# A change to a kernel

A Trainium2 kernel in raw Bass. Each change is traced through the code before it is run; then its result is given, and at the end why.

## The inputs

From the reference program:

~~~python
D_MODEL = 1024
BATCH = 1
SEQ = 1024
DEPTH = 1
D_MIX = D_MODEL
ROPE_THETA = 500000.0
Q_BLOCK = 128
NSA_HEADS = 8
NSA_KV_GROUPS = 2
NSA_HPG = NSA_HEADS // NSA_KV_GROUPS
NSA_HEAD_DIM = 64
NSA_ROPE_DIM = NSA_HEAD_DIM // 4
CMP_BLOCK = 32
CMP_STRIDE = 16
CMP_HIDDEN = 4 * NSA_HEAD_DIM
SLC_BLOCK = 64
SLC_TOPK = 16
WINDOW = 512
FORCE_SCORE = 1e9
MLA_HEADS = 8
MLA_NOPE_DIM = 64
MLA_ROPE_DIM = 32
MLA_V_DIM = 64
MLA_Q_RANK = 384
MLA_KV_RANK = 256
D_FF = 2816
ALPHA = (2.0 * DEPTH) ** 0.25
BETA = (8.0 * DEPTH) ** -0.25
N_MOD = 9
EPS = 1e-5
NSA_Q = NSA_HEADS * NSA_HEAD_DIM
NSA_KV = NSA_KV_GROUPS * NSA_HEAD_DIM
NSA_GATE = 3 * NSA_HEADS
IN_SIZES = [NSA_Q] + [NSA_KV] * 6 + [NSA_GATE, MLA_Q_RANK, MLA_KV_RANK, MLA_ROPE_DIM]
D_IN = sum(IN_SIZES)
kernel_name = "hymba_nsa_mla_macaron_deepnorm_adaln"
_drawn_inputs = setup_inputs
def setup_inputs(seed: int = 0) -> dict:
    key = jax.random.key(seed)
    ks = jax.random.split(key, 24)
    n = lambda k, shape, s: jax.random.normal(k, shape, jnp.float32) * s
    L = DEPTH
    return {
        "x": n(ks[0], (BATCH, SEQ, D_MODEL), 1.0),
        "c": n(ks[1], (BATCH, D_MODEL), 1.0),
        "w_ada": n(ks[2], (L, D_MODEL, N_MOD * D_MODEL), 0.25 * D_MODEL ** -0.5),
        "b_ada": n(ks[3], (L, N_MOD * D_MODEL), 0.01),
        "ln_g": 1.0 + n(ks[4], (L, 3, D_MODEL), 0.02),
        "ln_b": n(ks[5], (L, 3, D_MODEL), 0.02),
        "ffn1_wg": n(ks[6], (L, D_MODEL, D_FF), D_MODEL ** -0.5),
        "ffn1_wu": n(ks[7], (L, D_MODEL, D_FF), D_MODEL ** -0.5),
        "ffn1_wd": n(ks[8], (L, D_FF, D_MODEL), BETA * D_FF ** -0.5),
        "w_in": n(ks[9], (L, D_MODEL, D_IN), D_MODEL ** -0.5),
        "cmp_k_pos": n(ks[10], (L, CMP_BLOCK, NSA_HEAD_DIM), 0.02),
        "cmp_k_w1": n(ks[11], (L, CMP_BLOCK * NSA_HEAD_DIM, CMP_HIDDEN), (CMP_BLOCK * NSA_HEAD_DIM) ** -0.5),
        "cmp_k_w2": n(ks[12], (L, CMP_HIDDEN, NSA_HEAD_DIM), CMP_HIDDEN ** -0.5),
        "cmp_v_pos": n(ks[13], (L, CMP_BLOCK, NSA_HEAD_DIM), 0.02),
        "cmp_v_w1": n(ks[14], (L, CMP_BLOCK * NSA_HEAD_DIM, CMP_HIDDEN), (CMP_BLOCK * NSA_HEAD_DIM) ** -0.5),
        "cmp_v_w2": n(ks[15], (L, CMP_HIDDEN, NSA_HEAD_DIM), CMP_HIDDEN ** -0.5),
        "mla_q_norm": 1.0 + n(ks[16], (L, MLA_Q_RANK), 0.02),
        "mla_kv_norm": 1.0 + n(ks[17], (L, MLA_KV_RANK), 0.02),
        "mla_w_uq": n(ks[18], (L, MLA_Q_RANK, MLA_HEADS * (MLA_NOPE_DIM + MLA_ROPE_DIM)), MLA_Q_RANK ** -0.5),
        "mla_w_ukv": n(ks[19], (L, MLA_KV_RANK, MLA_HEADS * (MLA_NOPE_DIM + MLA_V_DIM)), MLA_KV_RANK ** -0.5),
        "w_out": n(ks[20], (L, D_MIX, D_MODEL), BETA * D_MIX ** -0.5),
        "ffn2_wg": n(ks[21], (L, D_MODEL, D_FF), D_MODEL ** -0.5),
        "ffn2_wu": n(ks[22], (L, D_MODEL, D_FF), D_MODEL ** -0.5),
        "ffn2_wd": n(ks[23], (L, D_FF, D_MODEL), BETA * D_FF ** -0.5),
    }
def setup_inputs(seed=0):
    import zlib
    import numpy as np
    out = dict(_drawn_inputs(seed))
    spreads = {}
    factors = {'b_ada': 7.767,
     'cmp_k_pos': 50.813,
     'cmp_k_w1': 3.713,
     'cmp_k_w2': 3.694,
     'cmp_v_pos': 64.0,
     'mla_q_norm': 8.0,
     'mla_kv_norm': 8.0}
    for name, (base, spread) in spreads.items():
        noise = np.random.default_rng([zlib.crc32(name.encode()), seed]).standard_normal(out[name].shape)
        drawn = base * np.exp(spread * noise) if base else spread * noise
        out[name] = __import__('jax').numpy.asarray(drawn.astype(out[name].dtype))
    for name, factor in factors.items():
        out[name] = (out[name] * factor).astype(out[name].dtype)
    return out
~~~

## The kernel

This version passes the check below. Parts that the changes do not touch are left out, as marked.

~~~python
from contextlib import ExitStack
import concourse.bass as bass
from concourse import mybir
F32 = mybir.dt.float32
F32R = mybir.dt.float32r
ALU = mybir.AluOpType
ACT = mybir.ActivationFunctionType
AX = mybir.AxisListType.X
P = 128
HALF = 512
T = 1024
D = 1024
TT = T // P
DC = D // P
D_FF = 2816
FC = D_FF // P
N_MOD = 9
EARLY = 2
# ... lines 19 to 21 left out
HD = 64
HEADS = 8
GROUPS = 2
HPG = HEADS // GROUPS
COL_Q = 0
# ... lines 27 to 36 left out
D_IN = COL_KR + ROPE_M
LATENTS = ((COL_CQ, Q_RANK), (COL_CKV, KV_RANK))
MD = HD + ROPE_M
COL_QM = HEADS * HD
LATENT_OUT = [COL_CQ + HALF] + [COL_QM + c * P for c in range(HEADS // 2 - 1)]
# ... lines 42 to 53 left out
class Scope:
    finished = []
    def __init__(self, nc, stage, side="left"):
        self.nc, self.stage, self.side, self.stack, self.sems = nc, stage, side, ExitStack(), []
    def __enter__(self):
        self.stack.__enter__()
        return self
    def __exit__(self, *a):
        Scope.finished += self.sems
        return self.stack.__exit__(*a)
    def sb(self, name, shape, dt=F32):
        return self.stack.enter_context(self.nc.sbuf_tensor(f"{self.stage}_{name}", shape, dt, side=self.side))
    def ps(self, name, shape):
        return self.stack.enter_context(self.nc.psum_tensor(f"{self.stage}_{name}", shape, F32))
    def sem(self, name):
        self.sems.append(self.nc.alloc_semaphore(f"{self.stage}_{name}"))
        return self.sems[-1]
    def block(self):
        return self.stack.enter_context(self.nc.Block())
def column_sums(pe, ones, part, vectors, cols, done):
    for at, n in enumerate(vectors):
# ... lines 75 to 78 left out
    for at, n in enumerate(vectors):
# ... lines 80 to 84 left out
    SLOTS = 4
    def __init__(self, s, banks, units, ident):
        self.banks, self.units, self.ident = banks, units, ident
# ... lines 88 to 95 left out
    def bank(self, m):
        return self.tp[:, m % self.banks, :]
    def pe(self, pe, m):
        if m >= self.banks:
            pe.wait_ge(self.bank_read, m - self.banks + 1)
        for i, tile in enumerate(self.units[m][0]):
            t = pe.transpose(self.bank(m)[:, i * P:(i + 1) * P], tile, self.ident[:, :])
        t.then_inc(self.turned, 1)
    def act(self, act, m):
        tiles, hi, lo, scale, shift = self.units[m]
# ... lines 106 to 120 left out
        tiles, hi, lo, scale, shift = self.units[m]
# ... lines 122 to 138 left out
    def __init__(self, s, norm_rows):
        self.norm_rows = norm_rows
        self.ticks = s.sem("ticks")
        if norm_rows is not None:
            self.gain, self.offset = s.sb("gain", [P, D]), s.sb("offset", [P, D])
            self.rows_in = s.sem("rows_in")
    def load(self, sp):
        if self.norm_rows is not None:
            for place, rows in zip((self.gain, self.offset), self.norm_rows):
                sp.dma_start(place[:, :], rows.to_broadcast([P, D])).then_inc(self.rows_in, 16)
# ... lines 149 to 160 left out
class Normalise:
    def __init__(self, s, x_sb, name=""):
        self.x_sb = x_sb
        self.stats = s.sb(name + "stats", [P, TT, 2, 6])
        self.mv = s.sb(name + "mv", [P, TT, 2])
# ... lines 166 to 169 left out
        self.eps_set, self.halved, self.known = s.sem(name + "eps_set"), s.sem(name + "halved"), s.sem(name + "known")
        self.rooted, self.inverted, self.factored = (s.sem(name + x) for x in ("rooted", "inverted", "factored"))
        self.normed = s.sem(name + "normed")
    def set_eps(self, dve):
        dve.memset(self.eps[:, :], EPS).then_inc(self.eps_set, 1)
    def begin(self, dve):
        self.set_eps(dve)
        self.statistics(dve, 0)
    def statistics(self, dve, i):
        for h in range(2):
            dve.bn_stats(self.stats[:, i, h, :], self.x_sb[:, i, h * HALF:(h + 1) * HALF]).then_inc(self.halved, 1)
        dve.wait_ge(self.halved, 2 * (i + 1))
        dve.bn_aggr(self.mv[:, i, :], self.stats[:, i, :, :].rearrange("p h s -> p (h s)")).then_inc(self.known, 1)
    def factor(self, dve, i):
        if i + 1 < TT:
            self.statistics(dve, i + 1)
        self.invert(dve, i)
    def invert(self, dve, i):
        dve.wait_ge(self.rooted, i + 1)
        dve.reciprocal(self.rstd[:, i:i + 1], self.std[:, i:i + 1]).then_inc(self.inverted, 1)
        dve.wait_ge(self.inverted, i + 1)
        dve.scalar_tensor_tensor(out=self.minus_mean[:, i:i + 1], in0=self.mv[:, i, 0:1], scalar=-1.0,
                                 in1=self.rstd[:, i:i + 1], op0=ALU.mult, op1=ALU.mult).then_inc(self.factored, 1)
    def root(self, act, i):
        if i == 0:
            act.wait_ge(self.eps_set, 1)
        act.wait_ge(self.known, i + 1)
        act.activation(self.std[:, i:i + 1], self.mv[:, i, 1:2], ACT.Sqrt, bias=self.eps[:, 0:1]).then_inc(self.rooted, 1)
    def apply(self, act, i):
        if i + 1 < TT:
            self.root(act, i + 1)
        self.normalise(act, i)
    def normalise(self, act, i):
        act.wait_ge(self.factored, i + 1)
        x = self.x_sb[:, i, :]
        act.activation(x, x, ACT.Identity, scale=self.rstd[:, i:i + 1], bias=self.minus_mean[:, i:i + 1]).then_inc(self.normed, 1)
KC = DC // 2
BLEND = ("a11", "s2", "s3", "s1", "a12", "a22", "s4")
WEIGHTS = ("b11", "t2", "t3", "t1", "b21", "t4", "b22")
PRODUCTS = tuple(zip(BLEND, WEIGHTS, (0, 1, 2, 3, 0, 2, 3), (False,) * 4 + (True,) * 3))
PAIRS = FC // 2
# ... lines 211 to 218 left out
AT = {step: n for n, step in enumerate(STEP)}
STEPS = len(STEP)
RING, SLOTS, LANES = 5, 7, 4
LAST_STEPS = range(STEPS - RING, STEPS)
SPLITS = tuple(2 if p in (P4, P3) else 1 for p, _ in STEP)
COPY_AT, PACE = 4, 7
# ... lines 225 to 235 left out
def landed(q):
    return sum(32 if step_of(at)[0] in (P1, P4, P2) else 16 for at in range(q % SLOTS, q + 1, SLOTS))
# ... lines 238 to 244 left out
TILES = {C22: (0, 1), P4: (0, 0), P2: (1, 0), P3: (1, 1)}
PLAIN = ("b11", "b12", "b21", "b22")
# ... lines 247 to 267 stand in the diff
        return self.early_ring[m % 4] if m < 2 * KC else self.late_ring[m % 2]
    def placed_by(self, m):
        return max(0, m - 3) if m < 2 * KC else max(2 * KC, m - 1)
# ... lines 271 to 282 left out
class SplitFfn:
    def __init__(self, nc, s, stage, wg, wu, wd, h_dram, ident, plan):
        self.nc, self.h_dram, self.ident, self.plan = nc, h_dram, ident, plan
        self.src = {"g": wg[0].rearrange("(c p) n -> p c n", p=P), "u": wu[0].rearrange("(c p) n -> p c n", p=P)}
# ... lines 287 to 296 stand in the diff
            self.u3 = a.sb("u3", [P, 2, HALF])
        with Scope(nc, stage + "B") as b:
# ... lines 299 to 306 left out
        with Scope(nc, stage + "R", side="right") as r:
# ... lines 308 to 311 left out
            self.pair = r.sb("pair", [P, PAIRS, D])
            self.u2_y = r.sb("u2_y", [P, 4, HALF])
            self.spare = r.sb("spare", [P, D])
            self.p7 = r.sb("p7", [P, 4, HALF])
        with Scope(nc, stage + "S", side="right") as r:
            self.a_hi, self.a_lo = {}, {}
            for name in ("a22", "s2", "s1", "s3", "a11", "s4", "a12"):
                self.a_hi[name] = r.sb(f"{name}_hi", [P, KC, HALF], F32R)
                self.a_lo[name] = r.sb(f"{name}_lo", [P, KC, HALF], F32R)
            self.a_hi["a21"], self.a_lo["a21"] = self.a_hi["s4"], self.a_lo["s4"]
        self.raw_in = {k: s.sem(f"raw_in_{k}") for k in "gu"}
        self.placed, self.turned = s.sem("placed"), s.sem("turned")
        self.a_rounded = {n: s.sem(f"{n}_rounded") for n in BLEND + ("a21",)}
        self.a_split = {n: s.sem(f"{n}_split") for n in BLEND + ("a21",)}
        self.s_made = {n: s.sem(f"{n}_made") for n in ("s1", "s2", "s3", "s4")}
        self.t_made, self.first_split = s.sem("t_made"), s.sem("first_split")
        self.rounded, self.split = s.sem("rounded"), s.sem("split")
        self.made, self.copied, self.mixed = s.sem("made"), s.sem("copied"), s.sem("mixed")
        self.silu_done, self.h_made, self.h_out = s.sem("silu_done"), s.sem("h_made"), s.sem("h_out")
        self.gate_in = s.sem("gate_in")
        self.slot_in = [s.sem(f"slot_in{m}") for m in range(SLOTS)]
# ... lines 333 to 336 left out
        self.taken, self.gated, self.drained = s.sem("taken"), s.sem("gated"), s.sem("drained")
        self.x_back = [s.sem(f"x_back{i}") for i in range(TT)]
# ... lines 339 to 347 left out
        last = 0
        for (g, w), at in SLOT.items():
# ... lines 350 to 359 left out
    def load(self, sp, f):
        for k in "gu":
            sp.dma_start(self.raw[k][:, :, :], self.src[k][:, :, f * P:(f + 1) * P]).then_inc(self.raw_in[k], 16)
# ... lines 363 to 370 left out
    def store_hidden(self, sp, f):
        if f:
            sp.wait_ge(self.h_out, 32 * f)
        places = ((1, self.u3[:, f % 2, :]), (0, self.c12[:, :]))
        for half, place in places if f > 1 else places[::-1]:
# ... lines 376 to 392 left out
    def round_plain(self, act, f, w):
        act.wait_ge(self.raw_in["ug"[w in ("b11", "b21")]], 16 * (f + 1))
        slot = SLOT[f, w]
        if self.slot_free(f, slot):
            act.wait_ge(self.made, self.slot_free(f, slot))
        act.activation(self.b_hi[slot][:, :], self.block_of(w), ACT.Copy).then_inc(self.rounded, 1)
# ... lines 399 to 408 left out
        at, k = divmod(m, KC)
# ... lines 410 to 416 left out
    def place(self, act, uf, m, scale, shift):
        at, k = divmod(m, KC)
        blk = self.plan.quarters[at]
        c = blk % 2 * KC + k
        act.wait_ge(self.turned, m + 1)
        act.activation(uf[:, blk, k, :], self.banks[:, self.plan.bank(m), :], ACT.Identity, scale=scale[:, c:c + 1],
                       bias=shift[:, c:c + 1]).then_inc(self.placed, 1)
# ... lines 424 to 448 left out
        pool.tensor_tensor(self.blend_place(uf, "s3", k), uf[:, 0, k, :], uf[:, 2, k, :], ALU.subtract).then_inc(self.s_made["s3"], 1)
# ... lines 450 to 453 left out
        dve.tensor_tensor(uf[:, 2, k, :], uf[:, 2, k, :], uf[:, 3, k, :], ALU.add).then_inc(self.s_made["s1"], 1)
# ... lines 455 to 457 left out
        dve.tensor_tensor(uf[:, 0, k, :], uf[:, 2, k, :], uf[:, 0, k, :], ALU.subtract).then_inc(self.s_made["s2"], 1)
# ... lines 459 to 461 left out
        eng.tensor_tensor(uf[:, 1, k, :], uf[:, 1, k, :], uf[:, 0, k, :], ALU.subtract).then_inc(self.s_made["s4"], 1)
# ... lines 463 to 467 left out
        a, _, bank, joins = next(p for p in PRODUCTS if p[1] == w)
# ... lines 469 to 495 left out
        bank, a, slot = 4 * f + PLACE[what], f"a{t + 1}{d + 1}", SLOT[f, w]
# ... lines 497 to 507 left out
    def open_products(self, pe, first, last):
        for f, what, d in self.plan.opening[first:last]:
            self.plain_product(pe, f, what, d)
# ... lines 511 to 516 left out
        bank = self.banks[:, 4 * (f % 2) + (1, 2, 3, 2, 3)[n], :]
# ... lines 518 to 558 left out
        out, gate = ((self.c12[:, :], self.silu_1[:, :]), (self.u3[:, f, :], self.c21[:, :]))[t]
        bank = self.banks[:, 4 * f + PLACE[f"u{t}"], :]
# ... lines 561 to 686 left out
        for at, part in enumerate(parts):
# ... lines 688 to 705 left out
        rows = slice(i * P, (i + 1) * P)
        for at, (h, w) in enumerate(((hi, hi), (hi, lo), (lo, hi))):
# ... lines 708 to 735 left out
        for at, p in COPIES:
# ... lines 737 to 750 left out
        bank = self.banks[:, 4 * QUAD[p] + i, :]
# ... lines 752 to 766 left out
        cols = slice(e * HALF, (e + 1) * HALF)
# ... lines 768 to 798 left out
def feed_forward_first(nc, c, w_ada, b_ada, ln_g, ln_b, x, rope_table, weights, h_dram, ident, ones, table, shift, scale, silu_c,
# ... lines 800 to 804 left out
    ffn = SplitFfn(nc, s, "ffn1", *weights, h_dram, ident, ByColumns())
    ffn.x_sb, ffn.gate, ffn.h_raw, ffn.gate_count, ffn.grown_by = x_sb, gate, h_raw, 1, TT
    ffn.slots = [ffn.raw[k][:, :, :].rearrange("p c n -> p (c n)") for k in "gu"] + [h_raw[:, :, :].rearrange("p a n -> p (a n)")]
    ffn.slots += [ffn.spare[:, :], ffn.gain_rows[:, :], ffn.offset_rows[:, :], part_late[:, 0, :]]
    b_cols = cols[:, 6 * DC:8 * DC]
    ps = ffn.banks[:, 0, :]
# ... lines 811 to 814 left out
    early, summed, modulated = s.sem("early"), s.sem("summed"), s.sem("modulated")
# ... lines 816 to 829 left out
        for at, rows in ((0, ln_g[0].rearrange("n (c p) -> (n c) p", p=P)), (3 * DC, ln_b[0].rearrange("n (c p) -> (n c) p", p=P)),
                         (6 * DC, b_ada[:, 0:EARLY * D].rearrange("l (n p) -> (l n) p", p=P))):
# ... lines 832 to 1096 left out
    def _(pe):
# ... lines 1098 to 1137 left out
        ffn.last_steps(pe)
        pe.wait_ge(weighed, count)
# ... lines 1140 to 1151 stand in the diff
    folded, offset_scaled, x_kept = s.sem("folded"), s.sem("offset_scaled"), s.sem("x_kept")
    g_row, b_row = out_rows[0]
# ... lines 1154 to 1159 left out
    block = s.block()
    def passing(i):
# ... lines 1162 to 1172 stand in the diff
                ffn.load_next(sp, f)
            if f == 2:
                ffn.blended(sp)
                sp.dma_start(gate[:, :], gate_dram.to_broadcast([P, D])).then_inc(ffn.gate_in, 16)
                for rows, place in zip(norm_rows, (g_row, b_row)):
                    sp.dma_start(place[:, :], rows.to_broadcast([P, D])).then_inc(ffn.rows_in, 16)
# ... lines 1179 to 1218 left out
    def _(pool):
# ... lines 1220 to 1223 left out
        for f in range(2, FC):
# ... lines 1225 to 1229 left out
            if f - 1 in FETCH_AT:
# ... lines 1231 to 1234 left out
                pool.tensor_tensor(passing(i), passing(i), g_row[:, :], ALU.mult).then_inc(gain_applied, 1)
                pool.wait_ge(gain_applied, i + 1)
                pool.tensor_tensor(passing(i), passing(i), b_row[:, :], ALU.add).then_inc(offset_added, 1)
# ... lines 1238 to 1244 left out
        for i in range(TT // 2):
            pool.wait_ge(scaled, i + 1)
            pool.dma_start(out_dram[0, i * P:(i + 1) * P, :], x_sb[:, i, :], accum_op=ALU.add).then_inc(stored_first, 16)
        for i in range(TT // 2, SHARED):
            pool.wait_ge(final.normed, i + 1)
# ... lines 1250 to 1270 stand in the diff
            ffn.round_blend(act, uf, "a21", k)
        act.wait_ge(x_kept, 16 * TT)
        for k in range(KC):
            ffn.place(act, uf, 3 * KC + k, gain, offset)
        for k in range(KC):
            ffn.round_blend(act, uf, "s3", k)
# ... lines 1277 to 1294 left out
        for f in range(2, FC):
# ... lines 1296 to 1307 left out
            if f == FETCH_AT[0] - 1:
                act.wait_ge(ffn.rows_in, 32)
                for row in (g_row, b_row):
                    act.activation(row[:, :], row[:, :], ACT.Copy, scale=ALPHA).then_inc(rows_scaled, 1)
# ... lines 1312 to 1318 left out
        for i in range(TT // 2, TT):
            final.root(act, i)
            if i < SHARED:
                act.wait_ge(centred, i - TT // 2 + 1)
                act.wait_ge(final.inverted, i + 1)
                act.activation(x_sb[:, i, :], x_sb[:, i, :], ACT.Copy, scale=final.rstd[:, i:i + 1]).then_inc(final.normed, 1)
    @block.vector
    def _(dve):
# ... lines 1327 to 1348 stand in the diff
            ffn.split_blend(dve, uf, "a21", k)
            ffn.make_s3(dve, uf, k)
        for k in range(KC):
            ffn.split_blend(dve, uf, "s3", k)
        for k in range(KC):
            ffn.split_blend(dve, uf, "a22", k)
# ... lines 1355 to 1410 left out
        for i in range(TT // 2, TT):
# ... lines 1412 to 1416 left out
            dve.wait_ge(final.halved, 12 + i - TT // 2 + 1)
            dve.bn_aggr(final.mv[:, i, :], final.stats[:, i, :, :].rearrange("p h s -> p (h s)")).then_inc(final.known, 1)
            dve.wait_ge(final.known, i + 1)
            dve.scalar_tensor_tensor(out=x, in0=x, scalar=final.mv[:, i, 0:1], in1=g_row[:, :], op0=ALU.subtract,
                                     op1=ALU.mult).then_inc(centred, 1)
# ... lines 1422 to 1427 left out
            for half in ([slice(0, D)] if i < TT - 1 else [slice(0, HALF), slice(HALF, D)]):
                dve.scalar_tensor_tensor(out=x[:, half], in0=x[:, half], scalar=final.rstd[:, i:i + 1], in1=b_row[:, half],
# ... lines 1430 to 1442 stand in the diff
        ffn.open_products(pe, 5, 6)
        for m in range(3 * KC, 4 * KC):
            ffn.turn(pe, x_early, uf, m)
        ffn.open_products(pe, 6, len(ffn.plan.opening))
        for f in range(2, FC):
            for w in WEIGHTS:
# ... lines 1449 to 1452 left out
def norm_turn(nc, stage, x_sb, n, norm_cols, shift, scale, ident, u_hi, u_lo, chunks, ones, part_late, gate_dram, shifts, scales):
    with Scope(nc, stage) as s:
        gain = s.sb("gain", [P, DC])
        offset = s.sb("offset", [P, DC])
        folded, offset_scaled = s.sem("folded"), s.sem("offset_scaled")
        gate = s.sb("gate", [P, 2, D])
        rows = s.ps("rows", [P, 2, D])
        cols = s.ps("cols", [P, 2, DC])
        cols_summed, cols_out = s.sem("cols_summed"), s.sem("cols_out")
        rows_summed, gate_made, gate_out = s.sem("rows_summed"), s.sem("gate_made"), s.sem("gate_out")
        turn = Turn(s, 3, row_units(x_sb, gain, offset, u_hi, u_lo), ident)
# ... lines 1464 to 1500 left out
class Chunks:
    SLOTS = 4
    def __init__(self, s, w_dram, width, gate_dram=None, begun=False, places=None):
        self.width, self.gate_dram, self.begun, self.places = width, gate_dram, begun, places
        self.raw = places[0] if places else s.sb("w_raw", [P, self.SLOTS, width])
        self.landed = [s.sem(f"w_landed{k}") for k in range(self.SLOTS)]
        self.src = w_dram.rearrange("(c p) n -> p c n", p=P)
        if gate_dram is not None:
            self.gate = places[1] if places else s.sb("gate", [P, w_dram.shape[1]])
            self.gate_in = s.sem("gate_in")
# ... lines 1511 to 1518 left out
        self.hi_ready, self.split = s.sem("hi_ready"), s.sem("split")
# ... lines 1520 to 1525 left out
    def load(self, sp, n, c):
        k = c % self.SLOTS
        sp.dma_start(self.raw[:, k, :], self.src[:, c, bass.ds(n * self.width, self.width)]).then_inc(self.landed[k], 16)
# ... lines 1529 to 1533 left out
def project(nc, stage, chunks, blocks, u_hi, u_lo, out, out_in=None, beside=None, u_raw=None, reload=None, ahead=None):
    slots, width, gated_too = chunks.SLOTS, chunks.width, chunks.gate_dram is not None
    raw, landed = chunks.raw, chunks.landed
    with Scope(nc, stage) as s:
        if not chunks.begun:
            chunks.home(s)
        hi, lo, hi_ready, split = chunks.hi, chunks.lo, chunks.hi_ready, chunks.split
# ... lines 1541 to 1545 left out
        acc = s.ps("acc", [P, TT, HALF])
        gated = s.sem("gated")
        used, row_done, taken = s.sem("used"), s.sem("row_done"), s.sem("taken")
        u_hi_done, u_split = s.sem("u_hi_done"), s.sem("u_split")
# ... lines 1550 to 1557 left out
        def steps(eng, one, begun=False):
# ... lines 1559 to 1579 left out
            def load(n, first=0):
                for c in range(first, DC):
                    sp.wait_ge(split, n * DC + c - slots + 1)
                    chunks.load(sp, n, c)
# ... lines 1584 to 1614 left out
            def take(n):
                if not gated_too:
                    for i in range(TT):
                        act.wait_ge(row_done, n * TT + i + 1)
                        act.activation(out[:, i, bass.ds(n * width, width)], acc[:, i, 0:width],
                                       ACT.Copy).then_inc(taken, 1)
# ... lines 1621 to 1625 left out
        def _(dve):
# ... lines 1627 to 1646 left out
            def take(n):
                if gated_too:
                    if n == 0:
                        dve.wait_ge(*out_in)
                    for i in range(TT):
                        dve.wait_ge(row_done, n * TT + i + 1)
                        at = out[:, i, bass.ds(n * width, width)]
                        dve.tensor_tensor(at, at, acc[:, i, 0:width], ALU.add).then_inc(taken, 1)
            if gated_too:
                dve.wait_ge(chunks.gate_in, 16)
# ... lines 1657 to 1663 left out
        def _(pe):
            def one(n):
                for c in range(DC):
                    pe.wait_ge(split, n * DC + c + 1)
                    if u_raw is not None and n == 0:
                        pe.wait_ge(u_split, c + 1)
                    for i in range(TT):
                        if c == 0 and later(n, 0):
                            pe.wait_ge(taken, (n - 1) * TT + i + 1)
                        for m, (u, w) in enumerate(((u_hi, hi), (u_hi, lo), (u_lo, hi))):
                            last = pe.matmul(acc[:, i, 0:width], u[:, c, i * P:(i + 1) * P], w[:, c % slots, :],
                                             start=(c == 0 and m == 0), stop=(c == DC - 1 and m == 2))
                        if c == DC - 1:
                            last.then_inc(row_done, 1)
# ... lines 1678 to 1683 stand in the diff
    wide = lambda table: table.unsqueeze(1).to_broadcast([P, heads, half])
    a, b, c, d = (tmp[:, k, 0:heads * half].rearrange("p (h j) -> p h j", j=half) for k in range(4))
    if n:
        eng.wait_ge(sem, n)
    eng.tensor_tensor(a, x1, wide(cos), ALU.mult).then_inc(sem, 1)
    eng.tensor_tensor(b, x2, wide(sin), ALU.mult).then_inc(sem, 1)
    eng.tensor_tensor(c, x2, wide(cos), ALU.mult).then_inc(sem, 1)
    eng.tensor_tensor(d, x1, wide(sin), ALU.mult).then_inc(sem, 1)
    eng.wait_ge(sem, n + 4)
    eng.tensor_tensor(x1, a, b, ALU.subtract).then_inc(sem, 1)
    eng.tensor_tensor(x2, c, d, ALU.add).then_inc(sem, 1)
    return sem, n + 6
class RopeSparse:
    def __init__(self, s):
        self.tmp = s.sb("rope_tmp", [P, 4, (HEADS + GROUPS) * ROPE_N // 2])
        self.ticks = (s.sem("roped"), 0)
# ... lines 1700 to 1702 left out
        for col, heads in ((COL_Q, HEADS + GROUPS), (COL_KS, GROUPS), (COL_KW, GROUPS)):
            at = h[:, i, col:col + heads * HD].rearrange("p (h d) -> p h d", d=HD)
            self.ticks = rope_rows(eng, at, heads, half, cos, sin, self.tmp, self.ticks)
class RopeLatent:
    def __init__(self, s, name, heads, col, width):
        self.heads, self.col, self.width = heads, col, width
        self.tmp = s.sb(name + "_tmp", [P, 4, heads * ROPE_M // 2])
        self.ticks = (s.sem(name), 0)
# ... lines 1711 to 1713 left out
        at = h[:, i, self.col:self.col + self.heads * self.width].rearrange("p (h d) -> p h d", d=self.width)
        at = at[:, :, self.width - ROPE_M:self.width]
        self.ticks = rope_rows(eng, at, self.heads, half, cos, sin, self.tmp, self.ticks)
def sparse_inputs(nc, stage, h, table, gates, ident, pos, w1_sb, w_in, w2, k_hi, k_lo, v, kc_hi, kc_lo, vc, rstd):
    with Scope(nc, stage) as s:
# ... lines 1719 to 1726 left out
        root = s.sb("root", [P, 2, TT])
# ... lines 1728 to 1876 left out
    def __init__(self, s, ident, ident_r, causal, window, compressed):
        self.ident, self.ident_r, self.causal, self.window, self.compressed = ident, ident_r, causal, window, compressed
        self.width = 2 * P + TT * CMP_PAD
        self.m = s.sb("m", [P, self.width])
        self.zeroed, self.cut = s.sem("zeroed"), s.sem("cut")
# ... lines 1882 to 1889 left out
        last = m[:, 2 * P:self.width].rearrange("p (i n) -> p i n", n=CMP_PAD)
# ... lines 1891 to 1905 left out
        self.gain = s.sb("gain", [P, (Q_RANK + KV_RANK) // P])
# ... lines 1907 to 1916 left out
        self.h, self.table, self.weights = h, table, weights
# ... lines 1918 to 1935 left out
            self.hi_ready, self.split = s.sem("hi_ready"), s.sem("split")
            self.v_done, self.v_hi_done, self.v_lo_done, self.q_done, self.q_taken = (
                s.sem(x) for x in ("v_done", "v_hi_done", "v_lo_done", "q_done", "q_taken"))
        self.chunks = [(weights.ukv, ukv_hi, ukv_lo, c, weights.ukv_in) for c in range(self.kv_chunks)]
# ... lines 1940 to 1949 left out
    def sp(self, sp):
        pass
    def pool(self, pool):
        for n, (raw, hi, lo, c, landed) in enumerate(self.chunks):
# ... lines 1954 to 1956 left out
        raw, hi, lo, c, landed = self.chunks[n]
# ... lines 1958 to 2222 left out
    def sp(self, sp):
        if self.ahead is not None:
            self.ahead(sp)
        if self.behind is not None:
            sp.wait_ge(self.ring_full, max(m for x, m in self.ring_no.items() if x[0] == "stage") + 1)
            self.behind(sp)
# ... lines 2229 to 2388 left out
            def pe(self, pe, t, side):
                g, i = divmod(t, TT)
                for pair in range(2):
                    col = COL_Q + (g * HPG + 2 * pair) * HD
                    last = pe.transpose(side[:, pair * P:(pair + 1) * P], h[:, i, col:col + P], ident[:, :])
                return last
            def act(self, act, t, side):
                for rows, hi, lo in self.places(t, side):
                    last = act.activation(hi, rows, ACT.Copy, scale=NSA_SCALE)
                return last
            def dve(self, dve, t, side):
                for rows, hi, lo in self.places(t, side):
                    last = dve.scalar_tensor_tensor(out=lo, in0=rows, scalar=NSA_SCALE, in1=hi.bitcast(F32),
                                                    op0=ALU.mult, op1=ALU.subtract)
                return last
# ... lines 2404 to 2436 left out
            def act(self, act, group, out_ps, other):
                for own, here, there in self.halves(group, out_ps):
                    last = act.activation(other[own, 0:2 * P].rearrange("p (c q) -> p c q", c=2), there, ACT.Copy)
                return last
            def dve(self, dve, group, out_ps, other):
                g, i = group // TT, tiles[group % TT]
                for own, here, there in self.halves(group, out_ps):
                    at = h[own, i, COL_Q + g * HPG * HD:COL_Q + (g + 1) * HPG * HD].rearrange("p (c q) -> p c q", c=2)
                    last = dve.tensor_tensor(at, here, other[own, 0:2 * P].rearrange("p (c q) -> p c q", c=2), ALU.add)
                return last
# ... lines 2447 to 2493 left out
            def act(self, act, what, side):
                for rows, hi, lo in self.places(what, side):
                    last = act.activation(hi, rows, ACT.Copy)
                return last
            def dve(self, dve, what, side):
                for rows, hi, lo in self.places(what, side):
                    last = dve.tensor_tensor(lo, rows, hi.bitcast(F32), ALU.subtract)
                return last
# ... lines 2502 to 2516 left out
            def act(self, act, group, out_ps, other):
                head = group // 2
                own, far = slice(head % 2 * HD, (head % 2 + 1) * HD), slice((1 - head % 2) * HD, (2 - head % 2) * HD)
                return act.activation(other[own, :], out_ps[far, :], ACT.Copy)
            def dve(self, dve, group, out_ps, other):
                head, half = divmod(group, 2)
                own, col = slice(head % 2 * HD, (head % 2 + 1) * HD), LATENT_OUT[head // 2]
                at = h[own, 4 * half:4 * half + 4, col:col + P]
                return dve.tensor_tensor(at, out_ps[own, :].rearrange("p (r q) -> p r q", q=P),
                                         other[own, :].rearrange("p (r q) -> p r q", q=P), ALU.add)
# ... lines 2527 to 2557 left out
def layer(nc, x, c, w_ada, b_ada, ln_g, ln_b, ffn1_wg, ffn1_wu, ffn1_wd, w_in, cmp_k_pos, cmp_k_w1, cmp_k_w2,
# ... lines 2559 to 2561 left out
    gate_dram = nc.dram_tensor("gate_rows", [2, D], F32, kind="Internal").ap()
# ... lines 2563 to 2565 left out
    x_rows = nc.dram_tensor("x_normed", [T, D], F32, kind="Internal").ap()
    with Scope(nc, "all") as a, Scope(nc, "far", side="right") as far:
# ... lines 2568 to 2575 left out
        norm_cols = cols[:, 0:6 * DC].rearrange("p (a n c) -> p a n c", a=2, n=3)
        x_out = a.sem("x_out")
        with ExitStack() as h_alive:
            with Scope(nc, "cmp_w", side="right") as early:
                cmp_w1 = early.sb("w1", [P, 2, CMP_PAIRS, CMP_HIDDEN])
            with Scope(nc, "mix_in", side="right") as r:
                with Scope(nc, "late") as t:
                    with Scope(nc, "early", side="right") as e:
                        x_early, early_w = e.sb("x", [P, TT, D]), e.sb("w", [P, 2, DC, EARLY, HALF])
# ... lines 2585 to 2590 left out
                    with Scope(nc, "ffn1") as w:
                        gate, h_raw = w.sb("gate", [P, D]), w.sb("h_raw", [P, 2, HALF])
# ... lines 2593 to 2596 left out
                    x_sb = x_early
                    u_hi = r.sb("u_hi", [P, DC, T], F32R)
                    u_lo = r.sb("u_lo", [P, DC, T], F32R)
                    chunks = Chunks(r, w_in[0], D_IN // 4, begun=True)
# ... lines 2601 to 2616 left out
            with Scope(nc, "sparse") as b:
# ... lines 2618 to 2629 left out
                latent_in = Scope(nc, "latent_w", side="right")
                latent_in.__enter__()
                latent_weights = LatentWeights(nc, latent_in, mla_w_uq, mla_w_ukv, mla_q_norm, mla_kv_norm)
                nsa = sparse_attention(nc, "nsa", h, k_hi, k_lo, v, kc_hi, kc_lo, vc, gates, ident, ident_r, causal, window,
                                       compressed, rstd, latent_weights.ahead)
# ... lines 2635 to 2640 stand in the diff
            ukv_hi = split.sb("ukv_hi", [P, 2, HEADS * P], F32R)
            ukv_lo = split.sb("ukv_lo", [P, 2, HEADS * P], F32R)
            slots_of = lambda at: at[:, :, :].rearrange("p a (b n) -> p (a b) n", n=HALF)
            places = (out_raw, out_gate, slots_of(kv_hi), slots_of(kv_lo))
            chunks = Chunks(split, w_out[0], HALF, gate_dram[0:1, :], places=places)
            with Scope(nc, "latent") as b:
# ... lines 2647 to 2652 left out
                latent_in.__exit__(None, None, None)
                with Scope(nc, "latent_k", side="right") as t:
                    k_hi = t.sb("k_hi", [P, 2, T], F32R)
                    k_lo = t.sb("k_lo", [P, 2, T], F32R)
                    mla = latent_attention(nc, "mla", h, k_hi, k_lo, kv_hi, kv_lo, ukv_hi, ukv_lo, v, ident, ident_r, causal,
                                           inputs, chunks.ahead)
# ... lines 2659 to 2674 stand in the diff
            gate, h_raw = w.sb("gate", [P, D]), w.sb("h_raw", [P, 2, HALF])
# ... lines 2676 to 2682 stand in the diff
def rope_rows_table():
    import numpy as np
# ... lines 2685 to 2703 left out
~~~

## The check

Each version is built for the chip and then run in the instruction-level simulator with its race detector on. The run must end, and the outputs must be finite and agree with the reference within bounds. A version can fail by a data race, a semaphore race, a deadlock, NaN or inf, wrong values, a read of memory that it has not written, or a refusal by the build. The simulator fills memory that was never written with NaN and refuses most reads of bytes that still belong to an earlier tile. The race detector takes semaphore waits and drains, with what follows from them, as order. Queue order serves between TensorE's matmuls and transposes, except in the row-tile case below; on another engine it does not order a compute instruction's write after an earlier compute instruction's read, whatever the distance. It also counts as data races, when nothing orders them, two engines on one PSUM bank and 32-partition quadrant, reads included; two matmuls from different row tiles of one tiling mode into one bank and quadrant; and two Pool instructions in which different Q7 cores both read or both write the same 16 partitions, the cores being counted from each operand's start partition. A wait on an engine's compute instruction covers its earlier compute instructions. Most reads of SBUF or PSUM bytes last written under another tensor's name are refused, padding included.

## Change 1, to the kernel above

~~~diff
--- before.py
+++ after.py
@@ -247,21 +247,29 @@
 SLOT = {(0, "b11"): "t1", (0, "b12"): "b11", (0, "b21"): "b21", (0, "b22"): "t4",
         (1, "b11"): "t2", (1, "b12"): "t3", (1, "b21"): "b22", (1, "b22"): "t1"}
 OPEN_HALVES = ((0, 0), (1, 0), (0, 1), (1, 1))
+TURN_AFTER = (4, 4, 5, 5, 5, 6, 6, 6)
 PLACE = {"g0": 0, "u0": 1, "g1": 2, "u1": 3}
 def plain_list(text):
     return tuple((int(x[0]), x[1:3], int(x[3])) for x in text.split())
 class ByRows:
     opening = plain_list("0g00 0u00 1g00 1u00 0g01 0u01 1g01 0g10 0u10 1g10 1u10 1u01 0g11 0u11 1g11 1u11")
     quarters = (0, 1, 2, 3)
+    slots = ("t1", "b11", "b21", "t4", "t2", "t3", "b22")
     free = {2: 4 * KC, 3: 4 * KC, 6: 4 * KC, 7: 4 * KC}
     ring = (2, 3, 6, 7)
     def bank(self, m):
         return self.ring[m % 4]
     def placed_by(self, m):
         return max(0, m - 3)
+class ByRowsSeam(ByRows):
+    def bank(self, m):
+        return self.ring[m % 2] if m < 2 * KC else self.ring[m % 4]
+    def placed_by(self, m):
+        return max(0, m - 1) if m < 2 * KC + 2 else max(2 * KC, m - 3)
 class ByColumns:
     opening = plain_list("0g00 0u00 0g10 0u10 1g10 1u10 1g00 1u00 0g01 0u01 1g01 1u01 0g11 0u11 1g11 1u11")
     quarters = (0, 2, 1, 3)
+    slots = WEIGHTS
     early_ring, late_ring = (4, 5, 3, 6), (4, 5)
     free = {3: 2 * KC, 6: 2 * KC, 4: 4 * KC, 5: 4 * KC}
     def bank(self, m):
@@ -287,10 +295,12 @@
         self.src_d = wd[0].rearrange("(f p) n -> f p n", p=P)
         self.banks = s.ps("banks", [P, 8, HALF])
         self.raw = {k: s.sb(f"raw_{k}", [P, DC, P]) for k in "gu"}
+        with Scope(nc, stage + "A0") as a:
+            self.under_temps = a.sb("under_t", [P, 4, HALF], F32R)
         with Scope(nc, stage + "A") as a:
             self.temps = a.sb("t", [P, 4, HALF])
             self.b_hi, self.b_lo = {}, {}
-            for w in WEIGHTS:
+            for w in self.plan.slots:
                 self.b_hi[w] = a.sb(f"{w}_hi", [P, HALF], F32R)
                 self.b_lo[w] = a.sb(f"{w}_lo", [P, HALF], F32R)
             self.u2, self.c12, self.c21, self.silu_1 = (a.sb(n, [P, HALF]) for n in ("u2", "c12", "c21", "silu_1"))
@@ -1140,12 +1150,13 @@
         pe.wait_ge(ffn.taken, TAKEN[P4] + 4)
         column_sums(pe, ones, part_late, (1, 2), columns, cols_summed)
 def feed_forward_last(nc, weights, h_dram, x_rows, gate_dram, norm_rows, ident, x_early, x_sb, uf, gate, h_raw, rest, n, norm_cols, shift,
-                      scale, s, out_rows, out_dram):
+                      scale, s, out_rows, out_dram, mix):
     norm, final = Normalise(s, x_early), Normalise(s, x_sb, "last_")
     s.sb("last_base", [P, 48])
     gain, offset = s.sb("gain", [P, DC]), s.sb("offset", [P, DC])
     s.sb("base", [P, 32])
-    ffn = SplitFfn(nc, s, "ffn2", *weights, h_dram, ident, ByRows())
+    ffn = SplitFfn(nc, s, "ffn2", *weights, h_dram, ident, ByRowsSeam())
+    mix.lo_late = ffn.under_temps
     ffn.x_sb, ffn.gate, ffn.h_raw, ffn.gate_count, ffn.grown_by = x_sb, gate, h_raw, 16, 0
     ffn.slots = [ffn.raw[k][:, :, :].rearrange("p c n -> p (c n)") for k in "gu"] + [h_raw[:, :, :].rearrange("p a n -> p (a n)")]
     ffn.slots += [ffn.spare[:, :]] + [rest[:, m * D:(m + 1) * D] for m in range(3)]
@@ -1162,11 +1173,13 @@
         return rest[:, i % 2 * D:(i % 2 + 1) * D]
     @block.sync
     def _(sp):
+        mix.sp(sp)
+        sp.wait_ge(mix.u_split, DC)
         ffn.load(sp, 0)
         for i in range(TT):
             sp.wait_ge(norm.normed, i + 1)
             sp.dma_start(x_rows[i * P:(i + 1) * P, :], x_early[:, i, :]).then_inc(x_kept, 16)
-            if i == 2:
+            if i == 3:
                 ffn.load_next(sp, 0)
         for f in range(1, FC):
             if f + 1 < FC:
@@ -1250,21 +1263,29 @@
             pool.dma_start(out_dram[0, i * P:(i + 1) * P, :], x_sb[:, i, :], accum_op=ALU.add).then_inc(stored_first, 16)
     @block.scalar
     def _(act):
-        norm.root(act, 0)
+        mix.act(act)
+        for w in PLAIN:
+            ffn.round_plain(act, 0, w)
         for i in range(TT // 2):
-            norm.apply(act, i)
-            ffn.round_plain(act, 0, PLAIN[i])
+            norm.root(act, i)
+            if i:
+                norm.normalise(act, i - 1)
+        norm.normalise(act, TT // 2 - 1)
         act.wait_ge(folded, 2)
         for k in range(KC):
             ffn.place(act, uf, k, gain, offset)
-        norm.apply(act, TT // 2)
-        for w in PLAIN[:2]:
-            ffn.round_plain(act, 1, w)
-        for i in range(TT // 2 + 1, TT):
-            norm.apply(act, i)
         for k in range(KC):
             ffn.place(act, uf, KC + k, gain, offset)
             ffn.round_blend(act, uf, "a12", k)
+        act.wait_ge(mix.row_done, 2 * TT)
+        ffn.round_plain(act, 1, PLAIN[0])
+        for i in range(TT // 2, TT):
+            norm.root(act, i)
+            if i > TT // 2:
+                norm.normalise(act, i - 1)
+            if i == TT // 2 + 1:
+                ffn.round_plain(act, 1, PLAIN[1])
+        norm.normalise(act, TT - 1)
         ffn.round_plain(act, 1, "b21")
         for k in range(KC):
             ffn.place(act, uf, 2 * KC + k, gain, offset)
@@ -1327,22 +1348,37 @@
         def scale_tile(i):
             dve.wait_ge(final.normed, i + 1)
             dve.tensor_tensor(x_sb[:, i, :], x_sb[:, i, :], g_row[:, :], ALU.mult).then_inc(scaled, 1)
-        norm.begin(dve)
-        for i in range(TT // 2 + 1):
-            norm.factor(dve, i)
-            if i == 3:
-                dve.tensor_tensor(gain[:, :], norm_cols[:, 0, n, :], scale, ALU.mult).then_inc(folded, 1)
-                dve.tensor_tensor(offset[:, :], norm_cols[:, 1, n, :], scale, ALU.mult).then_inc(offset_scaled, 1)
-                dve.wait_ge(offset_scaled, 1)
-                dve.tensor_tensor(offset[:, :], offset[:, :], shift, ALU.add).then_inc(folded, 1)
-        def more(k):
-            if k < 3:
-                norm.factor(dve, TT // 2 + 1 + k)
+        def first_half(i):
+            dve.bn_stats(norm.stats[:, i, 0, :], x_early[:, i, 0:HALF]).then_inc(norm.halved, 1)
+        def second_half(i):
+            dve.bn_stats(norm.stats[:, i, 1, :], x_early[:, i, HALF:D]).then_inc(norm.halved, 1)
+            dve.wait_ge(norm.halved, TT + TT // 2 + i - TT // 2 + 1)
+            dve.bn_aggr(norm.mv[:, i, :], norm.stats[:, i, :, :].rearrange("p h s -> p (h s)")).then_inc(norm.known, 1)
+        mix.dve(dve)
+        norm.set_eps(dve)
+        dve.tensor_tensor(gain[:, :], norm_cols[:, 0, n, :], scale, ALU.mult).then_inc(folded, 1)
+        dve.tensor_tensor(offset[:, :], norm_cols[:, 1, n, :], scale, ALU.mult).then_inc(offset_scaled, 1)
+        dve.wait_ge(offset_scaled, 1)
+        dve.tensor_tensor(offset[:, :], offset[:, :], shift, ALU.add).then_inc(folded, 1)
+        for i in range(TT // 2):
+            mix.take(dve, 1, i)
+            dve.wait_ge(mix.taken, TT + i + 1)
+            norm.statistics(dve, i)
+            if i:
+                norm.invert(dve, i - 1)
+        norm.invert(dve, TT // 2 - 1)
+        for i in range(TT // 2, TT):
+            first_half(i)
         for k in range(KC):
             ffn.round_blend_here(dve, uf, "a11", k)
             ffn.split_blend(dve, uf, "a11", k)
-        for k in range(3):
-            more(k)
+        for i in range(TT // 2, TT):
+            mix.take(dve, 1, i)
+            dve.wait_ge(mix.taken, TT + i + 1)
+            second_half(i)
+            if i > TT // 2:
+                norm.invert(dve, i - 1)
+        norm.invert(dve, TT - 1)
         for k in range(KC):
             ffn.split_blend(dve, uf, "a12", k)
         for k in range(KC):
@@ -1430,13 +1466,16 @@
                                          op0=ALU.mult, op1=ALU.add).then_inc(finished, 1)
     @block.tensor
     def _(pe):
-        pe.wait_ge(norm.normed, TT // 2)
-        for m in range(KC):
-            ffn.turn(pe, x_early, uf, m)
-        ffn.open_products(pe, 0, 1)
-        for m in range(KC, 2 * KC):
-            ffn.turn(pe, x_early, uf, m)
-        ffn.open_products(pe, 1, 5)
+        def between(c):
+            if c == TURN_AFTER[0]:
+                pe.wait_ge(norm.normed, TT // 2)
+            for m, after in enumerate(TURN_AFTER):
+                if after == c:
+                    ffn.turn(pe, x_early, uf, m)
+        mix.pe(pe, between)
+        ffn.open_products(pe, 0, 2)
+        pe.wait_ge(mix.taken, 2 * TT)
+        ffn.open_products(pe, 2, 5)
         pe.wait_ge(norm.normed, TT)
         for m in range(2 * KC, 3 * KC):
             ffn.turn(pe, x_early, uf, m)
@@ -1678,6 +1717,92 @@
                     if c < DC - 1:
                         last.then_inc(used, 1)
             steps(pe, one)
+class ProjectOut:
+    def __init__(self, nc, stage, chunks, hi_late, u_raw, u_hi, u_lo, out, reload):
+        self.chunks, self.hi_late, self.lo_late = chunks, hi_late, None
+        self.u_raw, self.u_hi, self.u_lo, self.out, self.reload = u_raw, u_hi, u_lo, out, reload
+        with Scope(nc, stage) as s:
+            self.acc = s.ps("acc", [P, TT, HALF])
+            self.gated, self.hi_ready, self.split = s.sem("gated"), s.sem("hi_ready"), s.sem("split")
+            self.used, self.row_done, self.taken = s.sem("used"), s.sem("row_done"), s.sem("taken")
+            self.u_hi_done, self.u_split, self.x_back = s.sem("u_hi_done"), s.sem("u_split"), s.sem("x_back")
+    def place(self, which, q):
+        if DC <= q < DC + Chunks.SLOTS:
+            return (self.hi_late, self.lo_late)[which][:, q - DC, :]
+        return self.chunks.places[2 + which][:, q % Chunks.SLOTS, :]
+    def landed(self, eng, q):
+        eng.wait_ge(self.chunks.landed[q % Chunks.SLOTS], (q // Chunks.SLOTS + 1) * 16)
+    def sp(self, sp):
+        for q in range(Chunks.SLOTS, 2 * DC):
+            sp.wait_ge(self.split, q - Chunks.SLOTS + 1)
+            self.chunks.load(sp, q // DC, q % DC)
+            if q == DC - 1:
+                for i in range(TT):
+                    sp.dma_start(self.out[:, i, :], self.reload[i * P:(i + 1) * P, :]).then_inc(self.x_back, 16)
+    def act(self, act):
+        slots = Chunks.SLOTS
+        for q in range(2 * DC):
+            if q < DC:
+                act.activation(self.u_hi[:, :, q, :].rearrange("p a (i n) -> p a i n", n=P),
+                               self.u_raw[q].rearrange("p (a i) n -> p a i n", a=2), ACT.Copy).then_inc(self.u_hi_done, 1)
+            act.wait_ge(self.gated, q + 1)
+            if slots <= q < DC:
+                act.wait_ge(self.used, q - slots + 1)
+            elif q == 2 * DC - 1:
+                act.wait_ge(self.row_done, TT)
+            elif q >= DC + slots:
+                act.wait_ge(self.used, q - DC + 1)
+            act.activation(self.place(0, q), self.chunks.raw[:, q % slots, :], ACT.Copy).then_inc(self.hi_ready, 1)
+    def low(self, dve, q):
+        raw = self.chunks.raw[:, q % Chunks.SLOTS, :]
+        cols = slice(q // DC * HALF, (q // DC + 1) * HALF)
+        self.landed(dve, q)
+        dve.tensor_tensor(raw, raw, self.chunks.gate[:, cols], ALU.mult).then_inc(self.gated, 1)
+        if q < DC:
+            dve.wait_ge(self.u_hi_done, q + 1)
+            dve.tensor_tensor(self.u_lo[:, :, q, :].rearrange("p a (i n) -> p a i n", n=P),
+                              self.u_raw[q].rearrange("p (a i) n -> p a i n", a=2),
+                              self.u_hi[:, :, q, :].bitcast(F32).rearrange("p a (i n) -> p a i n", n=P),
+                              ALU.subtract).then_inc(self.u_split, 1)
+        dve.wait_ge(self.hi_ready, q + 1)
+        dve.tensor_tensor(self.place(1, q), raw, self.place(0, q).bitcast(F32), ALU.subtract).then_inc(self.split, 1)
+    def take(self, dve, n, i):
+        dve.wait_ge(self.row_done, n * TT + i + 1)
+        at = self.out[:, i, n * HALF:(n + 1) * HALF]
+        dve.tensor_tensor(at, at, self.acc[:, i, :], ALU.add).then_inc(self.taken, 1)
+    def dve(self, dve):
+        dve.wait_ge(self.chunks.gate_in, 16)
+        for q in range(2 * DC - 1):
+            self.low(dve, q)
+        dve.wait_ge(self.x_back, 16 * TT)
+        for i in range(TT):
+            self.take(dve, 0, i)
+        self.low(dve, 2 * DC - 1)
+    def rows(self, pe, n, c, tiles):
+        q = n * DC + c
+        for i in tiles:
+            if n and c == 0:
+                pe.wait_ge(self.taken, i + 1)
+            cols = slice(i % 4 * P, (i % 4 + 1) * P)
+            for m, (u, which) in enumerate(((self.u_hi, 0), (self.u_hi, 1), (self.u_lo, 0))):
+                last = pe.matmul(self.acc[:, i, :], u[:, i // 4, c, cols], self.place(which, q),
+                                 start=(c == 0 and m == 0), stop=(c == DC - 1 and m == 2))
+            if c == DC - 1:
+                last.then_inc(self.row_done, 1)
+        return last
+    def pe(self, pe, between):
+        for c in range(DC):
+            pe.wait_ge(self.split, c + 1)
+            pe.wait_ge(self.u_split, c + 1)
+            last = self.rows(pe, 0, c, range(TT))
+            if c < DC - 1:
+                last.then_inc(self.used, 1)
+        for first in (0, TT // 2):
+            for c in range(DC):
+                pe.wait_ge(self.split, DC + c + 1)
+                self.rows(pe, 1, c, range(first, first + TT // 2))
+                if first:
+                    between(c)
 def rope_rows(eng, at, heads, half, cos, sin, tmp, ticks):
     sem, n = ticks
     x1, x2 = at[:, :, 0:half], at[:, :, half:2 * half]
@@ -2635,6 +2760,7 @@
             with Scope(nc, "out_w") as early:
                 early.sb("base", [P, 4 * T])
                 out_raw, out_gate = early.sb("raw", [P, Chunks.SLOTS, HALF]), early.sb("gate", [P, D])
+                hi_late = early.sb("hi_late", [P, Chunks.SLOTS, HALF], F32R)
             split = h_alive.enter_context(Scope(nc, "split"))
             kv_hi = split.sb("kv_hi", [P, 2, T], F32R)
             kv_lo = split.sb("kv_lo", [P, 2, T], F32R)
@@ -2659,16 +2785,12 @@
                     nsa.next = inputs
                     together(nc, "latent_heads", [nsa, inputs, mla])
             clear_semaphores(nc)
-            r = Scope(nc, "mix_out", side="right")
-            r.__enter__()
-            x_sb = r.sb("x", [P, TT, D])
-            u_hi = r.sb("u_hi", [P, DC, T], F32R)
-            u_lo = r.sb("u_lo", [P, DC, T], F32R)
-            x_back = r.sem("x_back")
             heads_out = [COL_Q + c * P for c in range(HEADS // 2)] + LATENT_OUT
-            project(nc, "out", chunks, 2, u_hi, u_lo, x_sb, (x_back, 16 * TT), u_raw=[h[:, :, col:col + P] for col in heads_out],
-                    reload=x_dram)
-        r.__exit__(None, None, None)
+            with Scope(nc, "mix_out", side="right") as r:
+                x_sb = r.sb("x", [P, TT, D])
+                u_hi = r.sb("u_hi", [P, 2, DC, HALF], F32R)
+                u_lo = r.sb("u_lo", [P, 2, DC, HALF], F32R)
+            mix = ProjectOut(nc, "out", chunks, hi_late, [h[:, :, col:col + P] for col in heads_out], u_hi, u_lo, x_sb, x_dram)
         with Scope(nc, "ffn2") as w:
             with Scope(nc, "plain2") as p:
                 uf = p.sb("u", [P, 4, KC, HALF])
@@ -2676,7 +2798,7 @@
             out_rows = (w.sb("g_row", [P, D]), w.sb("b_row", [P, D])), norm_rows(2)
             rest = w.sb("rest", [P, 4 * KC * HALF - 4 * D])
             feed_forward_last(nc, (ffn2_wg, ffn2_wu, ffn2_wd), h_dram[1], x_rows, gate_dram[1:2, :], norm_rows(1), ident, x_sb, x_sb,
-                              uf, gate, h_raw, rest, 1, norm_cols, shift[:, 2, :], scale[:, 2, :], w, out_rows, out)
+                              uf, gate, h_raw, rest, 1, norm_cols, shift[:, 2, :], scale[:, 2, :], w, out_rows, out, mix)
 INPUTS = ("x", "c", "w_ada", "b_ada", "ln_g", "ln_b", "ffn1_wg", "ffn1_wu", "ffn1_wd", "w_in", "cmp_k_pos", "cmp_k_w1",
           "cmp_k_w2", "cmp_v_pos", "cmp_v_w1", "cmp_v_w2", "mla_q_norm", "mla_kv_norm", "mla_w_uq", "mla_w_ukv",
           "w_out", "ffn2_wg", "ffn2_wu", "ffn2_wd")
~~~

### Trace

1. The diff, in order.
 - `TURN_AFTER`, `slots`, `ByRowsSeam`: the transposes' PSUM ring becomes banks 2, 3 for m below 8; the slot order changes on the left side.
 - `under_temps`: 8 KiB scope A0, closed, so under `temps`.
 - `feed_forward_last`: takes `mix`; its five queues begin with the output projection.
 - sync: `mix.sp`, a wait on `u_split`, `load_next` at i == 3.
 - scalar, vector, tensor: new order of norm, place, blend and transposes.
 - `ProjectOut`: PSUM `acc` (8 banks), nine semaphores, weight slots for q = 0..15.
 - `hi_late`: 8 KiB. `mix_out`: `x`, `u_hi`, `u_lo` on the right, closed before ffn2 is allocated; u is now `[P, 2, DC, HALF]`.

2. Weight slots. q = 0..7 use `q % 4`, q = 8..11 the late pair, q = 12..15 `q % 4` again. Is a slot rewritten under a matmul? At q = 4 ACT waits `used` 1 (c = 0 done); at q = 7, 4; at q = 12, 5, and slot 0 was last read at c = 4; at q = 14, 7; at q = 15, `row_done` 8, which covers c = 7. DVE writes the low part after `hi_ready` q+1. These waits close it. Nothing rewrites q = 8..15, which the second pass reads twice.

3. Raw slots. The load of q waits `split` q-3, after both readers of q-4. `landed` asks (q//4+1)*16: 16, 32, 48, 64 per slot, one DMA each, with q = 0..3 loaded ahead. Closed.

4. `lo_late` and `raw` may lie over `h`. DVE's write at q = 8 waits `hi_ready` 9; ACT had waited `gated` 9, which covers DVE's `u_split` 8 and so both readers of `u_raw`. `ffn.load` waits `u_split` 8. Ordered.

5. Deadlock? ACT's q = 15 needs `gated` 16, after DVE's eight takes, which need `row_done` 8 and `x_back` 128; the eight reloads are issued at q = 7. PE's second pass needs `split` 16, which follows. At c = 4 of the upper half PE waits `normed` 4; that needs takes 0..3 (`row_done` 12, already reached), `known`, `rooted`, `factored`, all issued earlier. DVE then needs `placed` for a11, from transposes after c = 4 and 5. ACT places eight before waiting `row_done` 16. No cycle.

6. Statistics. Tiles 0..3 bring `halved` to 8, four first halves to 12; `second_half(4)` waits 8+4+0+1 = 13, and tile 7 waits 16. The counts agree.

7. PSUM. While tiles 4..7 accumulate in banks 4..7, transposes use 2 and 3. `normed` 4 covers takes of tiles 2 and 3. `ring[m % 2]` with `placed_by` m-1: m = 2 waits 1, m = 7 waits 6; m = 8 returns to bank 2 after m = 6 and waits 7; m = 9 waits 8; m = 12 waits 9. `open_products(0, 2)` is f = 0, places 0 and 1. Banks 4 and 5 (f = 1) follow `wait_ge(mix.taken, 2 * TT)`. Closed. The Trainium skill's PSUM page demands such separation by bank and quadrant.

8. Left-side slots. ACT writes f = 0 into t1, b11, b21, t4 before the second pass ends, and t2 for f = 1 only after `row_done` 16. Whether the first four clear `kv_hi` and `kv_lo` depends on what else `h_alive` holds; those lines are left out. The wait set exactly at the fifth slot agrees with a boundary there; it is not settled.

9. Right side. `mix_out` takes x 32 KiB, `u_hi` 32, `u_lo` 32. The printed right-side scopes opened before it (`cmp_w`, `mix_in`, `early`, `latent_in`, `latent_k` among them) are closed, so it starts at `far`'s edge. Scope S of ffn2 starts there too, since R closes first. From that edge: a22 0–16, s2 16–32, s1 32–48, s3 48–64, a11 64–80, s4 80–96, a12 96–112. `u_lo` is 64–96, so a11 lies over half of it, and a12 is clear.

10. Which half? A right-side stack descends, while indices within a tensor ascend. `u_lo[:, 1]` (tiles 4..7) is then nearest the edge, 64–80, and `u_lo[:, 0]` is 80–96. So a11 covers `u_lo[:, 1]`: `a11_hi[k]` (64–72) covers c = 4+k, and `a11_lo[k]` covers c = k.

11. Is a11 written while that half is live? DVE runs `ffn.round_blend_here(dve, uf, "a11", k)` before `mix.take(dve, 1, 4)`. It needs `placed` k+1. Transposes m = 0 and 1 are issued after c = 4. So `a11_hi[1]` may be written once m = 1 is placed, and it covers c = 5, which PE reads afterwards in `self.rows(pe, 1, 5, range(4, 8))`. Likewise m = 2 and 3 follow c = 5, while k = 3 covers c = 7.

12. Could something hold DVE back? Its preceding waits, `row_done` 12, `taken` and `rooted` among them, are all from before the upper half ends. The body of `round_blend_here` is left out, but it belongs to `SplitFfn`, which holds no reference to `mix` or its `row_done`. ACT's `wait_ge(mix.row_done, 2 * TT)` comes after its placing of blocks 0 and 1, so it does not delay `placed` 1..4. Nothing printed orders the write after the reads.

13. Counter-check on the base. Were 16 KiB still held on the right when `mix_out` opened, a11 would cover `u_hi[:, 0]` and a12 `u_lo[:, 0]`, both dead by then, and the halved u layout would fit. The old code closed `mix_out` after `h_alive`, which would break stack order if `h_alive` held a right-side tensor. That favours the base of step 9, though omitted lines could say otherwise.

14. Forecast. Control flow, counts and banks hold. The one fault met is a11 over the live half of `u_lo`: an unordered DVE write and PE read. It rests on the right-side base and direction, and is likely rather than certain. The expected failure is a data race.

Verdict before the run: it fails with a data race (chance of passing: 46 in 100).

### Result

The version failed with a data race.

~~~text
RaceCondition: Single-core race (core 0)
WRITE(ffn2S_a11_hi) without proper synchronization with prior op READ(mix_out_u_lo) which is PE instruction #7016, but this WRITE is only synchronized with PE instructions through #7013.
Prior Instruction I-20846 :  PE Matmult out=[dt.float32@out_acc_set+2048:[[4096, 128], [1, 512]]] in=[dt.float32r@split_kv_hi_set+512:[[2048, 128], [1, 512]], dt.float32r@mix_out_u_lo_set+6656:[[8192, 128], [1, 128]]] start_tensor_calc=False stop_tensor_calc=False tile_size=(128, 128) tile_position=(0, 0) 
Current Instruction I-19035 : DVE TensorCopy wait:S[ffn2_placed]>=2 out=[dt.float32r@ffn2S_a11_hi_set+512:[[2048, 128], [1, 512]]] in=[dt.float32@plain2_u_set+512:[[8192, 128], [1, 512]]]  update:S[ffn2_a11_rounded]++1
~~~

## Trying a fix

Step 11 found it: DVE's `a11_hi` write at +512 (k = 1) waits only `ffn2_placed` 2, while PE reads `mix_out_u_lo` at 6656 = 4096 + 5·512, tile 4 at c = 5. A repair must put all a11 writes after `row_done` 16; k = 2, 3 share the slip.

~~~diff
--- before.py
+++ after.py
@@ -1370,4 +1370,5 @@
         for i in range(TT // 2, TT):
             first_half(i)
+        dve.wait_ge(mix.row_done, 2 * TT)
         for k in range(KC):
             ffn.round_blend_here(dve, uf, "a11", k)
~~~

`row_done` 16 comes from the last matmul of tile 7, so every read of `u_lo` precedes DVE's a11 writes. PE needs only ACT's `placed` and `normed` 4 to get there, and DVE has by then issued its share, so no cycle is seen. The later takes wait up to the same count. The remaining risk is a later overlap in left-out lines or a left-out wait of `round_blend`; success is likely. Chance of passing: 80 in 100.

The patched version passed the check.

The pass confirms that DVE can wait there for all of the second pass without a deadlock; the patched version was not run on a chip. The patch cures the fault but orders more than needed. "A repair must put all a11 writes after `row_done` 16" is too strong: k needs only the reads up to c = 4+k, so a later `TURN_AFTER` could also serve. a11's overlap with the upper tiles' products is given up.

## Why change 1 failed

The rule comes from the check: a write must be ordered after an earlier read, here across two engines. Before the change, `project` ran in its own scope before `feed_forward_last`, and that version passed the check, so no read of `u_lo` was left unordered with a11's writes. The Trainium skill's overview calls unsynchronised access to one memory a real hazard, so a chip could multiply an overwritten operand (not run).

The trace in hindsight. One line of step 1 is false: not five queues but four begin with the output projection, since `ProjectOut` has no Pool part and the diff leaves Pool's queue as it was; the fault does not depend on it. Step 11 decided it. Steps 9 and 10 rested on an unprinted base and on an assumed direction of the right-side stack; the message's offsets agree with both and answer the counter-check of step 13. Step 8 was left open on omitted lines; the patched version keeps the first four left-side slots and passes, so in the simulator they do no harm. Step 12 relied on the unprinted body of `round_blend_here`; the message shows no wait of DVE that reaches past #7013.

To carry over. When a stage is overlapped with the one before it, and its buffers reuse the earlier stage's space, map each early-written buffer onto the old operand by offset and check that waits or drains, directly or through other engines, order the write after the last use of that part.
